# A change to a kernel

A Trainium2 kernel in Tile. Each change is traced through the code before it is run; then its result is given, and at the end why.

## The inputs

From the reference program:

~~~python
D_MODEL = 1024
BATCH = 1
SEQ = 1024
DEPTH = 1
CHUNK = 64
HEAD_DIM = 64
RWKV_WIDTH = D_MODEL // 2
RWKV_HEADS = RWKV_WIDTH // HEAD_DIM
SC_WIDTH = D_MODEL // 4
SC_KERNEL = 3
CF_WIDTH = D_MODEL // 4
CF_KERNEL = 31
MIX_WIDTH = RWKV_WIDTH + SC_WIDTH + CF_WIDTH
IN_WIDTH = 3 * RWKV_WIDTH + 3 * SC_WIDTH + 2 * CF_WIDTH
DECAY_RANK = 64
ICLR_RANK = 64
GATE_RANK = 128
FFN_HIDDEN = ((8 * D_MODEL + 3 * 256 - 1) // (3 * 256)) * 256
NORM_EPS = 1e-6
LN_EPS = 1e-5
GN_EPS = 64e-5
kernel_name = "hymba_rwkv7_shortconv_conformer_trunk"
_drawn_inputs = setup_inputs
def setup_inputs(seed: int = 0) -> dict:
    key = jax.random.key(seed)
    ks = iter(jax.random.split(key, 40))
    nrm = lambda shape, s: jax.random.normal(next(ks), shape, jnp.float32) * s
    unif = lambda shape: jax.random.uniform(next(ks), shape, jnp.float32)
    L = DEPTH
    return {
        "x": nrm((BATCH, SEQ, D_MODEL), 1.0),
        "w_in": nrm((L, D_MODEL, IN_WIDTH), D_MODEL ** -0.5),
        "mu_rkv": unif((L, 3 * RWKV_WIDTH)),
        "mu_wag": unif((L, 3, D_MODEL)),
        "w0": nrm((L, RWKV_WIDTH), 0.5),
        "w1": nrm((L, D_MODEL, DECAY_RANK), D_MODEL ** -0.5),
        "w2": nrm((L, DECAY_RANK, RWKV_WIDTH), 0.5 * DECAY_RANK ** -0.5),
        "a0": nrm((L, RWKV_WIDTH), 0.5),
        "a1": nrm((L, D_MODEL, ICLR_RANK), D_MODEL ** -0.5),
        "a2": nrm((L, ICLR_RANK, RWKV_WIDTH), 0.5 * ICLR_RANK ** -0.5),
        "g1": nrm((L, D_MODEL, GATE_RANK), D_MODEL ** -0.5),
        "g2": nrm((L, GATE_RANK, RWKV_WIDTH), GATE_RANK ** -0.5),
        "k_k": 0.85 + nrm((L, RWKV_WIDTH), 0.05),
        "k_a": 1.0 + nrm((L, RWKV_WIDTH), 0.05),
        "r_k": nrm((L, RWKV_HEADS, HEAD_DIM), 0.1),
        "lnx_g": 1.0 + nrm((L, RWKV_WIDTH), 0.05),
        "lnx_b": nrm((L, RWKV_WIDTH), 0.01),
        "sc_conv_w": nrm((L, SC_KERNEL, SC_WIDTH), SC_KERNEL ** -0.5),
        "cf_conv_w": nrm((L, CF_KERNEL, CF_WIDTH), CF_KERNEL ** -0.5),
        "cf_conv_b": nrm((L, CF_WIDTH), 0.01),
        "cf_ln_g": 1.0 + nrm((L, CF_WIDTH), 0.05),
        "cf_ln_b": nrm((L, CF_WIDTH), 0.01),
        "w_o": nrm((L, MIX_WIDTH, D_MODEL), MIX_WIDTH ** -0.5),
        "w_gate": nrm((L, D_MODEL, FFN_HIDDEN), D_MODEL ** -0.5),
        "w_up": nrm((L, D_MODEL, FFN_HIDDEN), D_MODEL ** -0.5),
        "w_down": nrm((L, FFN_HIDDEN, D_MODEL), FFN_HIDDEN ** -0.5),
        "pre_mix_g": 1.0 + nrm((L, D_MODEL), 0.05),
        "post_mix_g": 1.0 + nrm((L, D_MODEL), 0.05),
        "pre_ffn_g": 1.0 + nrm((L, D_MODEL), 0.05),
        "post_ffn_g": 1.0 + nrm((L, D_MODEL), 0.05),
    }
def setup_inputs(seed=0):
    import zlib
    import numpy as np
    out = dict(_drawn_inputs(seed))
    spreads = {}
    factors = {'k_k': 64.0,
     'lnx_b': 21.553,
     'cf_conv_b': 7.924,
     'cf_ln_g': 2.705,
     'cf_ln_b': 22.234,
     'w1': 3.142,
     'w2': 3.128,
     'k_a': 3.255,
     'lnx_g': 4.107}
    for name, (base, spread) in spreads.items():
        noise = np.random.default_rng([zlib.crc32(name.encode()), seed]).standard_normal(out[name].shape)
        drawn = base * np.exp(spread * noise) if base else spread * noise
        out[name] = __import__('jax').numpy.asarray(drawn.astype(out[name].dtype))
    for name, factor in factors.items():
        out[name] = (out[name] * factor).astype(out[name].dtype)
    return out
~~~

## The kernel

This version passes the check below. Parts that the changes do not touch are left out, as marked.

~~~python
import math
from contextlib import ExitStack
import concourse.bass as bass
import concourse.tile as tile
from concourse import mybir
from concourse._compat import with_exitstack
F32 = mybir.dt.float32
F32R = mybir.dt.float32r
AF = mybir.ActivationFunctionType
ALU = mybir.AluOpType
AX = mybir.AxisListType
PSUM = bass.MemoryType.PSUM
DRAM = bass.MemoryType.DRAM
T = 1024
D = 1024
H = 512
NH = T // H
KT = D // 128
HID = 2816
NHID = HID // 128
KAP = math.exp(-0.5)
C_ID, C_TRI, C_BONES, C_CEN, C_LN = 0, 128, 256, 384, 512
C_MSTR, C_MINC, C_MOFF, C_I64, C_TT0, C_BIND, C_BM, C_MSEL = 640, 704, 768, 832, 896, 1152, 1154, 1156
C_N = 1158
FILL = 0.45
WB = 4
LOW = 0
V_MU, V_A0, V_KK, V_KA, V_RK, V_LG, V_LB = 0, 12, 16, 20, 24, 28, 32
V_SC, V_CFW, V_CFB, V_CFG, V_CFLB, V_PRE, V_PREF, V_WAG = 36, 42, 104, 106, 108, 110, 118, 126
V_N = 150
@with_exitstack
def tile_hymba_trunk(ctx, tc, x, w_in, vecs, w_l, w2a, a2, g2, w_o, w_gate, w_up, w_down,
                     gains, consts, out):
    nc = tc.nc
    te, ve, sc, gp, sy = nc.tensor, nc.vector, nc.scalar, nc.gpsimd, nc.sync
    cp = ctx.enter_context(tc.tile_pool(name="const", bufs=1))
    dr = ctx.enter_context(tc.tile_pool(name="scratch", bufs=1, space=DRAM))
    tp = ctx.enter_context(tc.tile_pool(name="acts", bufs=2))
    wp = ctx.enter_context(tc.tile_pool(name="weights", bufs=2))
    mp = ctx.enter_context(tc.tile_pool(name="work", bufs=1))
    sp = ctx.enter_context(tc.tile_pool(name="small", bufs=3))
    pA = ctx.enter_context(tc.tile_pool(name="pA", bufs=2, space=PSUM))
    pB = ctx.enter_context(tc.tile_pool(name="pB", bufs=4, space=PSUM))
    pS = ctx.enter_context(tc.tile_pool(name="pS", bufs=1, space=PSUM))
    cst = cp.tile([128, C_N], F32, name="cst")
    sy.dma_start(out=cst, in_=consts)
    vec = cp.tile([128, V_N], F32, name="vec")
    sy.dma_start(out=vec, in_=vecs)
    neg_half = cp.tile([128, 1], F32, name="neg_half")
    gp.memset(neg_half, -0.5)
    ident = cst[:, C_ID:C_ID + 128]
    def v1(col):
        return vec[:, col:col + 1]
    RING = {"e": 4, "ez": 4, "ld": 5, "am": 3, "AT": 1, "bv": 3, "sh": 2,  "RT": 3, "Vtok": 3, "Lo": 2, "Atok": 2,
            "Td": 1, "Nb": 1, "ZA": 4, "AKB": 2, "KB": 1, "Mg": 1, "yz": 1, "QM": 1, "Ac": 1, "Tc": 1, "tm": 1, "TT": 2}
    def wt(name, tag, shape, dtype=F32):
        return mp.tile(shape, dtype, name=name, tag=tag, bufs=RING[tag])
    ycat = dr.tile([D, T], F32, name="ycat")
    x1d = dr.tile([T, D], F32, name="x1d")
    mixd = [[[dr.tile([128, H], F32, name=f"mix{g}_{p}_{h}") for h in range(NH)] for p in range(4)] for g in range(5)]
    sgd = [dr.tile([H, 512], F32, name=f"sgd{h}") for h in range(NH)]
    def split(raw, hi, lo):
        sc.copy(hi, raw)
        ve.tensor_tensor(out=lo, in0=raw, in1=hi.bitcast(F32), op=ALU.subtract)
    def wsplit(raw, shape):
        hi = wp.tile(shape, F32R, name="whi", tag="whi", bufs=WB)
        lo = wp.tile(shape, F32R, name="wlo", tag="wlo", bufs=WB)
        split(raw, hi, lo)
        return hi, lo
    def weight(src):
        parts = []
        with tc.high_priority():
            for q in range(2):
                raw = wp.tile([128, 4, 128], F32, name="wraw", tag="wraw", bufs=3)
                sy.dma_start(out=raw, in_=src[:, 4 * q:4 * q + 4, :])
                parts.append(wsplit(raw, [128, 4, 128]))
        return parts
    def mm_unit(ps, w, act, stop=True):
        for k in range(KT):
            hi, lo = w[k // 4]
            mm3(ps, hi[:, k % 4, :], lo[:, k % 4, :], act[:, 0, k, :], act[:, 1, k, :], k == 0, stop and k == KT - 1)
            yield 0.65
    def mm3(ps, lhi, llo, rhi, rlo, start, stop):
        te.matmul(ps, lhsT=lhi, rhs=rhi, start=start, stop=False)
        te.matmul(ps, lhsT=lhi, rhs=rlo, start=False, stop=False)
        te.matmul(ps, lhsT=llo, rhs=rhi, start=False, stop=stop)
    def rsqrt_rows(pool, ssq, n, name):
        var = pool.tile([128, 1], F32, name=name + "v", tag="rsv")
        ve.tensor_scalar(out=var, in0=ssq, scalar1=1.0 / n, scalar2=1e-6, op0=ALU.mult, op1=ALU.add)
        rs = pool.tile([128, 1], F32, name=name + "r", tag="rsr")
        gp.tensor_tensor(out=rs, in0=var, in1=neg_half, op=ALU.pow)
        return rs
    def transpose_split(rows, gcol, hi, lo):
        for k in range(KT):
            pt = pB.tile([128, H], F32, name="pt", tag="b")
            for j in range(4):
                te.transpose(pt[:, j * 128:(j + 1) * 128], rows[j][:, k * 128:(k + 1) * 128], ident)
            sc.activation(hi[:, k, :], pt, AF.Copy, scale=v1(gcol + k))
            ve.scalar_tensor_tensor(out=lo[:, k, :], in0=pt, scalar=v1(gcol + k), in1=hi[:, k, :].bitcast(F32),
                                    op0=ALU.mult, op1=ALU.subtract)
    hT = []
    for h in range(NH):
        rows = []
        for j in range(4):
# ... lines 105 to 108 left out
            ssq = sp.tile([128, 1], F32, name="ssq", tag="ssq")
# ... lines 110 to 113 left out
        hh = tp.tile([128, 2, KT, H], F32R, name="hT", tag="T")
        transpose_split(rows, V_PRE, hh[:, 0], hh[:, 1])
        hT.append(hh)
    def t2(name, tag="e", w=H):
        return wt(name, tag, [128, w])
    def yz(name, shape):
        return wt(name, "yz", shape)
    def pb(name):
        return pB.tile([128, H], F32, name=name, tag="b")
    omu = mp.tile([128, 12], F32, name="omu")
    ve.tensor_scalar(out=omu, in0=vec[:, V_MU:V_MU + 12], scalar1=-1.0, scalar2=1.0, op0=ALU.mult, op1=ALU.add)
    oka = mp.tile([128, 4], F32, name="oka")
    ve.tensor_scalar(out=oka, in0=vec[:, V_KA:V_KA + 4], scalar1=-1.0, scalar2=1.0, op0=ALU.mult, op1=ALU.add)
    def unit(w, h, name, box):
        ps = pA.tile([128, H], F32, name=name, tag="a")
        yield from mm_unit(ps, w, hT[h])
        box.append(ps)
    def shift_tile(name, prev, n, tag="sh"):
        t = t2(name, tag, H + n)
        if prev is None:
            gp.memset(t[:, 0:n], 0.0)
        else:
            gp.tensor_copy(out=t[:, 0:n], in_=prev[:, H:H + n])
        return t
    def row_rstd(sqs, rhs, nrhs, scale, eps, name, floor=False, tag="e"):
        pn = pS.tile([128, 4, nrhs], F32, name=name + "p", tag="s")
# ... lines 140 to 143 left out
        va = sp.tile([128, 4, nrhs], F32, name=name + "v", tag="va")
        if floor:
            ve.tensor_scalar(out=va, in0=pn, scalar1=eps, scalar2=None, op0=ALU.max)
        else:
            ve.tensor_scalar(out=va, in0=pn, scalar1=scale, scalar2=eps, op0=ALU.mult, op1=ALU.add)
        rs = sp.tile([128, 4, nrhs], F32, name=name + "r", tag="rs")
        gp.tensor_tensor(out=rs, in0=va, in1=neg_half.unsqueeze(2).to_broadcast([128, 4, nrhs]), op=ALU.pow)
        rx = t2(name + "x", tag)
        gp.tensor_copy(out=rx.rearrange("p (j q c) -> p j q c", j=4, q=nrhs),
                       in_=rs.unsqueeze(3).to_broadcast([128, 4, nrhs, 128 // nrhs]))
        return rx
    def bcast_rows(rx, name):
        pr = pb(name)
        for j in range(4):
            te.transpose(pr[:, j * 128:(j + 1) * 128], rx[:, j * 128:(j + 1) * 128], ident)
        return pr
    cfa = [[None, None], [None, None]]
    def cf_group(i):
        vals = []
        wv = weight(w_in[18 + i])
        for h in range(NH):
            box = []
            yield from unit(wv, h, "pv", box)
            t = t2("cfv", "am")
            sc.copy(t, box[0])
            vals.append(t)
        wg = weight(w_in[20 + i])
        u = None
        for h in range(NH):
            box = []
            yield from unit(wg, h, "pg", box)
            sg = t2("cfs")
            sc.activation(sg, box[0], AF.Sigmoid)
            prev = u
            u = mp.tile([128, H + 30], F32, name="cfu", tag=("ZA", "AKB")[i], bufs=RING[("ZA", "AKB")[i]])
            if prev is None:
                gp.memset(u[:, 0:30], 0.0)
            else:
                gp.tensor_copy(out=u[:, 0:30], in_=prev[:, H:H + 30])
            ve.tensor_tensor(out=u[:, 30:], in0=vals[h], in1=sg, op=ALU.mult)
            taps.append(cf_taps(i, h, u))
    def cf_taps(i, h, u):
        acc = t2("cfa", "ld")
        ve.tensor_scalar(out=acc, in0=u[:, 0:H], scalar1=v1(V_CFW + i * 31), scalar2=v1(V_CFB + i),
                         op0=ALU.mult, op1=ALU.add)
        for q in range(1, 31):
            ve.scalar_tensor_tensor(out=acc, in0=u[:, q:q + H], scalar=v1(V_CFW + i * 31 + q), in1=acc,
                                    op0=ALU.mult, op1=ALU.add)
            yield
        cfa[i][h] = acc
    taps = []
    def tap():
        while taps:
            if next(taps[0], 1) is None:
                return
            taps.pop(0)
    def cf_units():
        for i in range(2):
            yield from cf_group(i)
    def cf_norm(h):
        pm = pb("cfm")
        for i in range(2):
            te.matmul(pm, lhsT=cst[:, C_LN:C_LN + 128], rhs=cfa[i][h], start=(i == 0), stop=(i == 1))
        sqs = []
        for i in range(2):
            xc = cfa[i][h]
            ve.tensor_tensor(out=xc, in0=xc, in1=pm, op=ALU.subtract)
            sq = t2("cfq")
            sc.activation(sq, xc, AF.Square)
            sqs.append(sq)
        pr = bcast_rows(row_rstd(sqs, cst[:, C_LN:C_LN + 2], 2, 1.0, 1e-5, "cfr"), "cfb")
        for i in range(2):
            xc = cfa[i][h]
            ve.tensor_tensor(out=xc, in0=xc, in1=pr, op=ALU.mult)
            z = t2("cfz")
            sc.activation(z, xc, AF.Identity, scale=v1(V_CFG + i), bias=v1(V_CFLB + i))
            s = t2("cfg")
            sc.activation(s, xc, AF.Sigmoid, scale=v1(V_CFG + i), bias=v1(V_CFLB + i))
            gp.tensor_tensor(out=z, in0=z, in1=s, op=ALU.mult)
            sy.dma_start(out=ycat[768 + i * 128:896 + i * 128, h * H:(h + 1) * H], in_=z)
    def lora():
        w2s = wt("w2s", "AT", [65, 512])
        sy.dma_start(out=w2s, in_=w2a)
        a2s = wt("a2s", "Td", [128, 512])
        sy.dma_start(out=a2s[64:128, :], in_=a2)
        g2s = wt("g2s", "Lo", [128, 512])
        sy.dma_start(out=g2s, in_=g2)
        for j in range(2):
            raw = wt("lraw", "yz", [128, KT, 128])
            sy.dma_start(out=raw, in_=w_l[j])
            wb = wt("lwb", "Mg", [128, KT, 128])
            wag = vec[:, V_WAG:V_WAG + 24].rearrange("p (m k) -> p m k", m=3)
            parts = [(0, 0, 64), (1, 64, 128)] if j == 0 else [(2, 0, 128)]
            for m, a, b in parts:
                gp.tensor_tensor(out=wb[:, :, a:b], in0=raw[:, :, a:b],
                                 in1=wag[:, m, :].unsqueeze(2).to_broadcast([128, KT, b - a]), op=ALU.mult)
            wa = raw
            gp.tensor_tensor(out=wa, in0=raw, in1=wb, op=ALU.subtract)
            sh = []
            for src in (wb, wa):
                ws = [wsplit(src[:, 4 * q:4 * q + 4, :], [128, 4, 128]) for q in range(2)]
                for h in range(NH):
                    box = []
                    yield from unit(ws, h, "pl", box)
                    if src is wb:
                        t = shift_tile("lsh", sh[0] if h else None, 1, "ez")
                        sc.copy(t[:, 1:H + 1], box[0])
                        sh.append(t)
                        continue
                    z = t2("lz", "am")
                    ve.tensor_tensor(out=z, in0=box[0], in1=sh[h][:, 0:H], op=ALU.add)
                    if j == 0:
                        zw = wt("zw", "am", [65, H])
                        gp.memset(zw[64:65, :], 1.0)
                        sc.activation(zw[0:64, :], z[0:64, :], AF.Tanh)
                        for q in range(4):
                            pw = pb("pw")
                            te.matmul(pw, lhsT=zw[:, q * 128:(q + 1) * 128], rhs=w2s, start=True, stop=True)
                            o = t2("sgo", "ez")
                            sc.activation(o, pw, AF.Sigmoid)
                            gp.dma_start(out=sgd[h][q * 128:(q + 1) * 128, :], in_=o)
                        for p in range(4):
                            pa_ = pb("pa_")
                            te.matmul(pa_, lhsT=a2s[64:128, p * 128:(p + 1) * 128], rhs=z[64:128, :],
                                      start=True, stop=True)
                            o = t2("ao", "ez")
                            sc.activation(o, pa_, AF.Sigmoid, bias=v1(V_A0 + p))
                            gp.dma_start(out=mixd[3][p][h], in_=o)
                    else:
                        sc.activation(z, z, AF.Sigmoid)
                        for p in range(4):
                            pg = pb("pg")
                            te.matmul(pg, lhsT=g2s[:, p * 128:(p + 1) * 128], rhs=z, start=True, stop=True)
                            o = t2("go", "ez")
                            sc.copy(o, pg)
                            gp.dma_start(out=mixd[4][p][h], in_=o)
    def rkv_units(p):
        for g in (1, 0, 2):
            w = weight(w_in[g * 4 + p])
            prev = None
            col = g * 4 + p
            for h in range(NH):
                box = []
                yield from unit(w, h, "prkv", box)
                raw = shift_tile("prw", prev, 1)
                prev = raw
                sc.copy(raw[:, 1:H + 1], box[0])
                t = t2("pm", "am")
                sc.activation(t, box[0], AF.Copy, scale=omu[:, col:col + 1])
                m = t2("m", "am")
                ve.scalar_tensor_tensor(out=m, in0=raw[:, 0:H], scalar=v1(V_MU + col), in1=t,
                                        op0=ALU.mult, op1=ALU.add)
                gp.dma_start(out=mixd[g][p][h], in_=m)
                yield 0.65
    def sc_units(i):
        cv = []
        w = weight(w_in[14 + i])
        for h in range(NH):
            box = []
            yield from unit(w, h, "psc", box)
            cc = t2("scc", "am")
            sc.copy(cc, box[0])
            cv.append(cc)
        w = weight(w_in[16 + i])
        u = None
        for h in range(NH):
            box = []
            yield from unit(w, h, "psu", box)
            u = shift_tile("scu", u, 2)
            ve.tensor_tensor(out=u[:, 2:H + 2], in0=box[0], in1=cv[h], op=ALU.mult)
            acc = cv[h]
            wc = V_SC + i * 3
            ve.tensor_scalar(out=acc, in0=u[:, 0:H], scalar1=v1(wc), scalar2=None, op0=ALU.mult)
            for q in (1, 2):
                ve.scalar_tensor_tensor(out=acc, in0=u[:, q:q + H], scalar=v1(wc + q), in1=acc,
                                        op0=ALU.mult, op1=ALU.add)
        w = weight(w_in[12 + i])
        for h in range(NH):
            box = []
            yield from unit(w, h, "psb", box)
            ve.tensor_tensor(out=cv[h], in0=box[0], in1=cv[h], op=ALU.mult)
            sy.dma_start(out=ycat[512 + i * 128:640 + i * 128, h * H:(h + 1) * H], in_=cv[h])
# ... lines 326 to 329 left out
    def tt4(j):
        return slice(j * 128, (j + 1) * 128)
    def c64(t):
        return t.rearrange("p (c t) -> p c t", t=64)
    class Unit:
        def __init__(self, p, h):
            self.p, self.h = p, h
            self.pc = slice(p * 128, (p + 1) * 128)
        def ld(self, name, src, tag="ld"):
            t = t2(name, tag)
            sy.dma_start(out=t, in_=src)
            return t
        def s0(self):
            p, h = self.p, self.h
            self.sg = t2("sg", "ld")
            sy.dma_start(out=self.sg.rearrange("p (j c) -> p j c", j=4),
                         in_=sgd[h].rearrange("(j p) c -> p j c", p=128)[:, :, self.pc])
            self.k = self.ld("k", mixd[1][p][h])
            self.a = self.ld("a", mixd[3][p][h])
            self.r = self.ld("r", mixd[0][p][h])
            self.v = self.ld("v", mixd[2][p][h])
        def s1(self):
            p, h = self.p, self.h
            sg, k, a, r, v = self.sg, self.k, self.a, self.r, self.v
            RT = self.RT = t2("RT", "RT")
# ... lines 355 to 360 left out
            E = self.E = sp.tile([128, 8, 65], F32, name="E", tag="E", bufs=1)
# ... lines 362 to 373 left out
            KB = self.KB = wt("KB", "KB", [128, 2, H])
# ... lines 375 to 377 left out
            Pc = self.Pc = sp.tile([128, 8], F32, name="Pc", tag="Pc")
# ... lines 379 to 385 left out
            AT = self.AT = t2("AT", "AT")
# ... lines 387 to 398 left out
        def s2(self):
            AT, KB, RT = self.AT, self.KB, self.RT
            AKB = self.AKB = wt("AKB", "AKB", [128, 2, 4, 2, 64])
# ... lines 402 to 413 left out
            AB = AKB.rearrange("p j c q s -> p (j c) q s")[:, :, 1, :]
# ... lines 415 to 422 left out
            TT = self.TT = wt("TT", "TT", [128, 8, 32])
            gp.tensor_copy(out=TT.rearrange("p a b -> p (a b)"), in_=cst[:, C_TT0:C_TT0 + 256])
            yield 0
            LT = self.LT = wt("LT", "Lo", [128, 2, 4, 64])
# ... lines 427 to 435 left out
            ZA = self.ZA = [wt("ZA", "ZA", [128, 4, 2, 128]) for _ in range(2)]
# ... lines 437 to 459 left out
            yield 0
        def s3(self):
            Mg, TT = self.Mg, self.TT
            tm = wt("tm", "tm", [128, 8, 32])
            for t in range(1, 32):
                ni = t // 4 + 1
                ve.tensor_tensor(out=tm[:, 0:ni, 0:t + 1], in0=TT[:, 0:ni, 0:t + 1],
                                 in1=Mg[:, t, 0:t + 1].unsqueeze(1).to_broadcast([128, ni, t + 1]), op=ALU.mult)
                ve.tensor_reduce(out=TT[:, 0:ni, t:t + 1], in_=tm[:, 0:ni, 0:t + 1], axis=AX.X, op=ALU.add)
                if t % 2 == 0:
                    yield 1.0
            Tc = wt("Tc", "Tc", [128, 8, 32])
            ve.transpose(out=Tc.rearrange("p n (i q) -> p i n q", q=4), in_=TT.rearrange("p a b -> p (a b)"))
            Td = self.Td = wt("Td", "Td", [128, 2, 4, 64])
            gp.tensor_tensor(out=Td.rearrange("p j c (b s) -> p (j c) b s", b=2),
                             in0=Tc.unsqueeze(2).to_broadcast([128, 8, 2, 32]),
                             in1=cst[:, C_MSEL:C_MSEL + 2].unsqueeze(1).unsqueeze(3).to_broadcast([128, 8, 2, 32]),
                             op=ALU.mult)
            yield 3.0
        def apply(self, lhs, rhs, name, group=False):
            res = []
            for jh in range(2):
                ps = pb(name)
                for c in range(8):
                    te.matmul(ps[hs[c % 2], (c // 2) * 128:(c // 2 + 1) * 128],
                              lhsT=lhs(jh, c // 2, hs[c % 2]), rhs=rhs(jh, c // 2, hs[c % 2]),
                              start=not group or c < 2, stop=True, skip_group_check=group)
                res.append(ps.rearrange("p (a b) -> p a b", a=4))
            return res
        def s4(self):
# ... lines 490 to 499 left out
            Z = yz("Z", [128, 2, 4, 128])
# ... lines 501 to 514 left out
            QM = self.QM = wt("QM", "QM", [128, 2, 4, 2, 64])
# ... lines 516 to 543 left out
        def s6(self):
            p, h, QM, Pc, Nb = self.p, self.h, self.QM, self.Pc, self.Nb
            if h == 0:
                S = sp.tile([128, 64], F32, name="S", tag="S", bufs=2)
                gp.memset(S, 0.0)
            else:
                S = state[p]
            pya = pS.tile([128, H], F32, name="pya", tag="ya", bufs=1)
            for c in range(8):
                q = c // 2
                yc = slice(c * 64, (c + 1) * 64)
                ps = pS.tile([128, 64], F32, name="pst", tag="s", bufs=1)
                for jh in range(2):
                    te.matmul(ps[hs[jh], :], lhsT=cst[hs[jh], C_I64:C_I64 + 64], rhs=Nb[hs[jh], q, c % 2, :],
                              start=True, stop=False)
                for jh in range(2):
                    te.matmul(ps[hs[jh], :], lhsT=QM[hs[jh], c % 2, q, 1, :], rhs=S[hs[jh], :],
                              start=False, stop=True)
                Sn = sp.tile([128, 64], F32, name="S", tag="S", bufs=2)
                sc.activation(Sn, ps, AF.Copy, scale=Pc[:, c:c + 1])
                for jh in range(2):
                    te.matmul(pya[hs[jh], yc], lhsT=S[hs[jh], :], rhs=QM[hs[jh], c % 2, q, 0, :],
                              start=True, stop=True)
                S = Sn
                yield 0.65
            state[p] = S
            y = t2("y", "ez")
            ve.tensor_tensor(out=y, in0=pya, in1=self.Yb, op=ALU.add)
            g = self.ld("g", mixd[4][p][h], "ez")
            sq2 = t2("sq2", "ez")
            sc.activation(sq2, y, AF.Square)
            yield 1.3
            rx = row_rstd([sq2], cst[:, C_BIND:C_BIND + 2], 2, 1.0 / 64, 64e-5, "gn", tag="ez")
            yield 3.0
            prs = bcast_rows(rx, "prs")
            ve.tensor_tensor(out=y, in0=y, in1=prs, op=ALU.mult)
            ve.scalar_tensor_tensor(out=y, in0=y, scalar=v1(V_LG + p), in1=self.bv, op0=ALU.mult, op1=ALU.add)
            ve.scalar_tensor_tensor(out=y, in0=y, scalar=v1(V_LB + p), in1=g, op0=ALU.add, op1=ALU.mult)
            sy.dma_start(out=ycat[self.pc, h * H:(h + 1) * H], in_=y)
            yield 0
    def drain(g):
        for _ in g:
            pass
    done = [0]
    def filler_gen():
        for p in range(1, 4):
            yield from rkv_units(p)
            done[0] = p
        for i in range(2):
            yield from sc_units(i)
    def low(g):
        while True:
            with tc.high_priority(offset=-LOW):
                c = next(g, None)
            if c is None:
                return
            yield c
    filler = low(filler_gen())
    debt = [0.0]
    def fill(x):
        debt[0] += x * FILL
        while debt[0] > 0:
            c = next(filler, None)
            if c is None:
                debt[0] = 0.0
                return
            debt[0] -= c
    def need_rkv(p):
        while done[0] < p and next(filler, None) is not None:
            pass
    def weave(*gens):
        live = list(gens)
        while live:
            for g in list(live):
                c = next(g, None)
                if c is None:
                    live.remove(g)
                elif c:
                    fill(c)
    def drain_taps(g):
        for _ in g:
            tap()
    drain_taps(cf_units())
    drain_taps(lora())
    drain_taps(rkv_units(0))
    while taps:
        tap()
    for h in range(NH):
        cf_norm(h)
    units = [Unit(p, h) for p in range(4) for h in range(NH)]
    units[0].s0()
    weave(units[0].s1())
    def chain(*gens):
        for g in gens:
            yield from g
    drain(units[0].s2())
    for n, u in enumerate(units):
        gens = [u.s3()]
        if n:
            gens.append(chain(units[n - 1].s4(), units[n - 1].s6()))
        if n + 1 < len(units):
            nx = units[n + 1]
            need_rkv(nx.p)
            nx.s0()
            gens.append(chain(nx.s1(), nx.s2()))
        weave(*gens)
    weave(chain(units[-1].s4(), units[-1].s6()))
    drain(filler)
    gain = []
    for i, tag in ((0, "QM"), (1, "yz")):
        g = wt("gain", tag, [128, D])
        gp.dma_start(out=g, in_=gains[i:i + 1, :].to_broadcast([128, D]))
        gain.append(g)
    KORD = [4, 5, 6, 7, 0, 1, 2, 3]
    def load_y(h):
        yy = tp.tile([128, 2, KT, H], F32R, name="yT", tag="T")
        for k in KORD:
            raw = wp.tile([128, H], F32, name="wraw", tag="wraw", bufs=3)
            sy.dma_start(out=raw, in_=ycat[k * 128:(k + 1) * 128, h * H:(h + 1) * H])
            split(raw, yy[:, 0, k, :], yy[:, 1, k, :])
        return yy
    WO = ["ld"] * 5 + ["e"] * 4 + ["am"] * 3 + ["RT"] * 3 + ["bv"] * 3 + ["Vtok"] * 3 + ["Lo"] * 2 + ["AT"] + \
        ["Atok"] * 2 + ["ez"] * 4 + ["Td"] + ["sh"] * 2
    wo = {}
    def load_wo(dh):
        for k in KORD:
            raw = wp.tile([128, H], F32, name="wraw", tag="wraw", bufs=3)
            sy.dma_start(out=raw, in_=w_o[k * 128:(k + 1) * 128, dh * H:(dh + 1) * H])
            hi = wt("wohi", WO.pop(0), [128, H], F32R)
            lo = wt("wolo", WO.pop(0), [128, H], F32R)
            split(raw, hi, lo)
            wo[k, dh] = (hi, lo)
    yT = [load_y(0)]
    load_wo(0)
    load_wo(1)
    yT.append(load_y(1))
    hT2 = []
    for h in range(NH):
        rows = []
        for j in range(4):
            t0 = h * H + j * 128
            pms = []
            x1 = wt("x1", "AKB", [128, D])
            ssq = sp.tile([128, 2], F32, name="ssm", tag="ssm")
            pp, tg = ((pA, "a"), (pB, "b"))[j % 2]
            for dh in range(2):
                pm = pp.tile([128, H], F32, name="pmx", tag=tg)
                ds = slice(dh * H, (dh + 1) * H)
                for k in KORD:
                    mm3(pm, yT[h][:, 0, k, j * 128:(j + 1) * 128], yT[h][:, 1, k, j * 128:(j + 1) * 128],
                        wo[k, dh][0], wo[k, dh][1], k == KORD[0], k == KORD[-1])
                sc.activation(x1[:, ds], pm, AF.Square, accum_out=ssq[:, dh:dh + 1])
                pms.append(pm)
            ss = sp.tile([128, 1], F32, name="ss1", tag="ss1")
            ve.tensor_tensor(out=ss, in0=ssq[:, 0:1], in1=ssq[:, 1:2], op=ALU.add)
            rs = rsqrt_rows(sp, ss, D, "mx")
            xt = wt("xt", ("KB", "Mg")[j % 2], [128, D])
            sy.dma_start(out=xt, in_=x[t0:t0 + 128, :])
            for dh in range(2):
                ds = slice(dh * H, (dh + 1) * H)
                ve.scalar_tensor_tensor(out=x1[:, ds], in0=pms[dh], scalar=rs, in1=gain[0][:, ds],
                                        op0=ALU.mult, op1=ALU.mult)
            gp.tensor_tensor(out=x1, in0=x1, in1=xt, op=ALU.add)
            sy.dma_start(out=x1d[t0:t0 + 128, :], in_=x1)
            xs = wt("xs", "ZA", [128, D])
            ss2 = sp.tile([128, 1], F32, name="ss2", tag="ss2")
            sc.activation(xs, x1, AF.Square, accum_out=ss2)
            rs2 = rsqrt_rows(sp, ss2, D, "x1")
            ve.tensor_scalar(out=xs, in0=x1, scalar1=rs2, scalar2=None, op0=ALU.mult)
            rows.append(xs)
        hh = tp.tile([128, 2, KT, H], F32R, name="h2T", tag="T")
        transpose_split(rows, V_PREF, hh[:, 0], hh[:, 1])
        hT2.append(hh)
    ACC = (["ld"] * 5 + ["e"] * 4 + ["ez"] * 4 + ["Lo"] * 2 + ["sh"])
    acc = {}
    for i in range(8):
        for dh in range(2):
            acc[i, dh] = wt("acc", ACC[2 * i + dh], [128, H])
    FT = ["ZA"] * 4 + ["AKB"] * 2 + ["KB", "Mg"]
    XT = ["RT"] * 3 + ["Atok"] * 2 + ["Td", "AT"]
    DW = {"dhi": "bv", "dlo": "Vtok"}
    nf = 0
    for hb in range(NHID // 2):
        fs = []
        for j in range(2):
            wg = weight(w_gate[hb * 2 + j])
            wu = weight(w_up[hb * 2 + j])
            ss = []
            def gate(h):
                pg = pA.tile([128, H], F32, name="pg", tag="a")
                for _ in mm_unit(pg, wg, hT2[h]):
                    pass
                s = wt("s", "am", [128, H])
                sc.activation(s, pg, AF.Sigmoid)
                ve.tensor_tensor(out=s, in0=pg, in1=s, op=ALU.mult)
                ss.append(s)
            def up(h):
                s = ss[h]
                pu = pA.tile([128, H], F32, name="pu", tag="a")
                for _ in mm_unit(pu, wu, hT2[h]):
                    pass
                ve.tensor_tensor(out=s, in0=pu, in1=s, op=ALU.mult)
                f = wt("f", FT[len(fs) + 4 * (hb % 2)], [128, 2, H], F32R)
                split(s, f[:, 0, :], f[:, 1, :])
                fs.append(f)
# ... lines 749 to 756 left out
        for dh in range(2):
            for j in range(2):
                with tc.high_priority():
                    raw = wp.tile([128, H], F32, name="wraw", tag="wraw", bufs=3)
# ... lines 761 to 769 left out
        def down(i, dh):
            h, jj = i // 4, i % 4
            pd = pB.tile([128, H], F32, name="pd", tag="b")
            for j in range(2):
                f = fs[j * 2 + h]
                mm3(pd, f[:, 0, jj * 128:(jj + 1) * 128], f[:, 1, jj * 128:(jj + 1) * 128],
                    wd[j, dh][0], wd[j, dh][1], j == 0, j == 1)
            a = acc[i, dh]
            if hb == 0:
                sc.copy(a, pd)
            else:
                ve.tensor_tensor(out=a, in0=pd, in1=a, op=ALU.add)
# ... lines 782 to 786 left out
        for i in range(8):
            ssq = sp.tile([128, 2], F32, name="ssm", tag="ssm")
# ... lines 789 to 797 left out
            ss = sp.tile([128, 1], F32, name="ss1", tag="ss1")
# ... lines 799 to 826 left out
def kernel(**inputs):
# ... lines 828 to 833 left out
    def cols(a):
        a = np.asarray(a).reshape(-1, a.shape[-1] // 128, 128)
        return a.transpose(2, 0, 1).reshape(128, -1)
    def colblocks(w):
        n = w.shape[1] // 128
        return np.ascontiguousarray(w.reshape(KT, 128, n, 128).transpose(2, 1, 0, 3))
    vecs = np.concatenate(
        [cols(g["mu_rkv"]), cols(g["a0"]), cols(g["k_k"]), cols(g["k_a"]), cols(g["r_k"].reshape(1, 512)),
         cols(g["lnx_g"]), cols(g["lnx_b"]),
         g["sc_conv_w"][0].reshape(3, 2, 128).transpose(2, 1, 0).reshape(128, 6),
         g["cf_conv_w"][0].reshape(31, 2, 128).transpose(2, 1, 0).reshape(128, 62),
         cols(g["cf_conv_b"]), cols(g["cf_ln_g"]), cols(g["cf_ln_b"]), cols(g["pre_mix_g"]), cols(g["pre_ffn_g"]),
# ... lines 846 to 856 left out
    for name, a in feeds:
        a = np.ascontiguousarray(a)
        arrays[f"in_{name}"] = a
        args.append(nc.dram_tensor(f"in_{name}", a.shape, _mybir.dt.from_np(a.dtype), kind="ExternalInput").ap())
    args.append(nc.dram_tensor("out_0", (T, D), F32, kind="ExternalOutput").ap())
# ... lines 862 to 866 left out
~~~

## The check

Each version is built for the chip and then run in the instruction-level simulator with its race detector on. The run must end, and the outputs must be finite and agree with the reference within bounds. A version can fail by a data race, a semaphore race, a deadlock, NaN or inf, wrong values, a read of memory that it has not written, or a refusal by the build. The simulator fills memory that was never written with NaN and refuses most reads of bytes that still belong to an earlier tile. Tile gives a tile its slot at its first write; tiles of one tag take their slots in the order in which the code first writes them, while other ready work may be reordered; a deadlock over slots is found when the kernel is built.

## Change 1, to the kernel above

~~~diff
--- before.py
+++ after.py
@@ -1,5 +1,5 @@
 import math
-from contextlib import ExitStack
+from contextlib import ExitStack, nullcontext
 import concourse.bass as bass
 import concourse.tile as tile
 from concourse import mybir
@@ -22,7 +22,7 @@
 C_ID, C_TRI, C_BONES, C_CEN, C_LN = 0, 128, 256, 384, 512
 C_MSTR, C_MINC, C_MOFF, C_I64, C_TT0, C_BIND, C_BM, C_MSEL = 640, 704, 768, 832, 896, 1152, 1154, 1156
 C_N = 1158
-FILL = 0.45
+RATES = [1.5, 0.8, 0.5, 0.5, 0.5, 0.5, 0.5, 0.5, 0.5, 1.5]
 WB = 4
 LOW = 0
 V_MU, V_A0, V_KK, V_KA, V_RK, V_LG, V_LB = 0, 12, 16, 20, 24, 28, 32
@@ -43,9 +43,9 @@
     pB = ctx.enter_context(tc.tile_pool(name="pB", bufs=4, space=PSUM))
     pS = ctx.enter_context(tc.tile_pool(name="pS", bufs=1, space=PSUM))
     cst = cp.tile([128, C_N], F32, name="cst")
-    sy.dma_start(out=cst, in_=consts)
+    gp.dma_start(out=cst, in_=consts)
     vec = cp.tile([128, V_N], F32, name="vec")
-    sy.dma_start(out=vec, in_=vecs)
+    gp.dma_start(out=vec, in_=vecs)
     neg_half = cp.tile([128, 1], F32, name="neg_half")
     gp.memset(neg_half, -0.5)
     ident = cst[:, C_ID:C_ID + 128]
@@ -67,9 +67,9 @@
         lo = wp.tile(shape, F32R, name="wlo", tag="wlo", bufs=WB)
         split(raw, hi, lo)
         return hi, lo
-    def weight(src):
+    def weight(src, ahead=True):
         parts = []
-        with tc.high_priority():
+        with tc.high_priority() if ahead else nullcontext():
             for q in range(2):
                 raw = wp.tile([128, 4, 128], F32, name="wraw", tag="wraw", bufs=3)
                 sy.dma_start(out=raw, in_=src[:, 4 * q:4 * q + 4, :])
@@ -160,7 +160,7 @@
     cfa = [[None, None], [None, None]]
     def cf_group(i):
         vals = []
-        wv = weight(w_in[18 + i])
+        wv = weight(w_in[18 + i], i > 0)
         for h in range(NH):
             box = []
             yield from unit(wv, h, "pv", box)
@@ -183,7 +183,7 @@
             ve.tensor_tensor(out=u[:, 30:], in0=vals[h], in1=sg, op=ALU.mult)
             taps.append(cf_taps(i, h, u))
     def cf_taps(i, h, u):
-        acc = t2("cfa", "ld")
+        acc = t2("cfa", ("Vtok", "bv")[i])
         ve.tensor_scalar(out=acc, in0=u[:, 0:H], scalar1=v1(V_CFW + i * 31), scalar2=v1(V_CFB + i),
                          op0=ALU.mult, op1=ALU.add)
         for q in range(1, 31):
@@ -200,6 +200,10 @@
     def cf_units():
         for i in range(2):
             yield from cf_group(i)
+    def cf_norms():
+        for h in range(NH):
+            cf_norm(h)
+            yield 2.0
     def cf_norm(h):
         pm = pb("cfm")
         for i in range(2):
@@ -221,62 +225,63 @@
             sc.activation(s, xc, AF.Sigmoid, scale=v1(V_CFG + i), bias=v1(V_CFLB + i))
             gp.tensor_tensor(out=z, in0=z, in1=s, op=ALU.mult)
             sy.dma_start(out=ycat[768 + i * 128:896 + i * 128, h * H:(h + 1) * H], in_=z)
-    def lora():
-        w2s = wt("w2s", "AT", [65, 512])
-        sy.dma_start(out=w2s, in_=w2a)
-        a2s = wt("a2s", "Td", [128, 512])
-        sy.dma_start(out=a2s[64:128, :], in_=a2)
-        g2s = wt("g2s", "Lo", [128, 512])
-        sy.dma_start(out=g2s, in_=g2)
-        for j in range(2):
-            raw = wt("lraw", "yz", [128, KT, 128])
-            sy.dma_start(out=raw, in_=w_l[j])
-            wb = wt("lwb", "Mg", [128, KT, 128])
-            wag = vec[:, V_WAG:V_WAG + 24].rearrange("p (m k) -> p m k", m=3)
-            parts = [(0, 0, 64), (1, 64, 128)] if j == 0 else [(2, 0, 128)]
-            for m, a, b in parts:
-                gp.tensor_tensor(out=wb[:, :, a:b], in0=raw[:, :, a:b],
-                                 in1=wag[:, m, :].unsqueeze(2).to_broadcast([128, KT, b - a]), op=ALU.mult)
-            wa = raw
-            gp.tensor_tensor(out=wa, in0=raw, in1=wb, op=ALU.subtract)
-            sh = []
-            for src in (wb, wa):
-                ws = [wsplit(src[:, 4 * q:4 * q + 4, :], [128, 4, 128]) for q in range(2)]
-                for h in range(NH):
-                    box = []
-                    yield from unit(ws, h, "pl", box)
-                    if src is wb:
-                        t = shift_tile("lsh", sh[0] if h else None, 1, "ez")
-                        sc.copy(t[:, 1:H + 1], box[0])
-                        sh.append(t)
-                        continue
-                    z = t2("lz", "am")
-                    ve.tensor_tensor(out=z, in0=box[0], in1=sh[h][:, 0:H], op=ALU.add)
-                    if j == 0:
-                        zw = wt("zw", "am", [65, H])
-                        gp.memset(zw[64:65, :], 1.0)
-                        sc.activation(zw[0:64, :], z[0:64, :], AF.Tanh)
-                        for q in range(4):
-                            pw = pb("pw")
-                            te.matmul(pw, lhsT=zw[:, q * 128:(q + 1) * 128], rhs=w2s, start=True, stop=True)
-                            o = t2("sgo", "ez")
-                            sc.activation(o, pw, AF.Sigmoid)
-                            gp.dma_start(out=sgd[h][q * 128:(q + 1) * 128, :], in_=o)
-                        for p in range(4):
-                            pa_ = pb("pa_")
-                            te.matmul(pa_, lhsT=a2s[64:128, p * 128:(p + 1) * 128], rhs=z[64:128, :],
-                                      start=True, stop=True)
-                            o = t2("ao", "ez")
-                            sc.activation(o, pa_, AF.Sigmoid, bias=v1(V_A0 + p))
-                            gp.dma_start(out=mixd[3][p][h], in_=o)
-                    else:
-                        sc.activation(z, z, AF.Sigmoid)
-                        for p in range(4):
-                            pg = pb("pg")
-                            te.matmul(pg, lhsT=g2s[:, p * 128:(p + 1) * 128], rhs=z, start=True, stop=True)
-                            o = t2("go", "ez")
-                            sc.copy(o, pg)
-                            gp.dma_start(out=mixd[4][p][h], in_=o)
+    def lora(j):
+        if j == 0:
+            w2s = wt("w2s", "AT", [65, 512])
+            sy.dma_start(out=w2s, in_=w2a)
+            a2s = wt("a2s", "Td", [128, 512])
+            sy.dma_start(out=a2s[64:128, :], in_=a2)
+        else:
+            g2s = wt("g2s", "Nb", [128, 512])
+            sy.dma_start(out=g2s, in_=g2)
+        raw = wt("lraw", "yz", [128, KT, 128])
+        sy.dma_start(out=raw, in_=w_l[j])
+        wb = wt("lwb", "QM", [128, KT, 128])
+        wag = vec[:, V_WAG:V_WAG + 24].rearrange("p (m k) -> p m k", m=3)
+        parts = [(0, 0, 64), (1, 64, 128)] if j == 0 else [(2, 0, 128)]
+        for m, a, b in parts:
+            gp.tensor_tensor(out=wb[:, :, a:b], in0=raw[:, :, a:b],
+                             in1=wag[:, m, :].unsqueeze(2).to_broadcast([128, KT, b - a]), op=ALU.mult)
+        wa = raw
+        gp.tensor_tensor(out=wa, in0=raw, in1=wb, op=ALU.subtract)
+        sh = []
+        for src in (wb, wa):
+            ws = [wsplit(src[:, 4 * q:4 * q + 4, :], [128, 4, 128]) for q in range(2)]
+            for h in range(NH):
+                box = []
+                yield from unit(ws, h, "pl", box)
+                if src is wb:
+                    t = shift_tile("lsh", sh[0] if h else None, 1, "ez")
+                    sc.copy(t[:, 1:H + 1], box[0])
+                    sh.append(t)
+                    continue
+                z = t2("lz", "am")
+                ve.tensor_tensor(out=z, in0=box[0], in1=sh[h][:, 0:H], op=ALU.add)
+                if j == 0:
+                    zw = wt("zw", "am", [65, H])
+                    gp.memset(zw[64:65, :], 1.0)
+                    sc.activation(zw[0:64, :], z[0:64, :], AF.Tanh)
+                    for q in range(4):
+                        pw = pb("pw")
+                        te.matmul(pw, lhsT=zw[:, q * 128:(q + 1) * 128], rhs=w2s, start=True, stop=True)
+                        o = t2("sgo", "ez")
+                        sc.activation(o, pw, AF.Sigmoid)
+                        gp.dma_start(out=sgd[h][q * 128:(q + 1) * 128, :], in_=o)
+                    for p in range(4):
+                        pa_ = pb("pa_")
+                        te.matmul(pa_, lhsT=a2s[64:128, p * 128:(p + 1) * 128], rhs=z[64:128, :],
+                                  start=True, stop=True)
+                        o = t2("ao", "ez")
+                        sc.activation(o, pa_, AF.Sigmoid, bias=v1(V_A0 + p))
+                        gp.dma_start(out=mixd[3][p][h], in_=o)
+                else:
+                    sc.activation(z, z, AF.Sigmoid)
+                    for p in range(4):
+                        pg = pb("pg")
+                        te.matmul(pg, lhsT=g2s[:, p * 128:(p + 1) * 128], rhs=z, start=True, stop=True)
+                        o = t2("go", "ez")
+                        sc.copy(o, pg)
+                        gp.dma_start(out=mixd[4][p][h], in_=o)
     def rkv_units(p):
         for g in (1, 0, 2):
             w = weight(w_in[g * 4 + p])
@@ -581,89 +586,24 @@
             ve.scalar_tensor_tensor(out=y, in0=y, scalar=v1(V_LB + p), in1=g, op0=ALU.add, op1=ALU.mult)
             sy.dma_start(out=ycat[self.pc, h * H:(h + 1) * H], in_=y)
             yield 0
-    def drain(g):
-        for _ in g:
-            pass
-    done = [0]
-    def filler_gen():
-        for p in range(1, 4):
-            yield from rkv_units(p)
-            done[0] = p
-        for i in range(2):
-            yield from sc_units(i)
-    def low(g):
-        while True:
-            with tc.high_priority(offset=-LOW):
-                c = next(g, None)
-            if c is None:
-                return
-            yield c
-    filler = low(filler_gen())
-    debt = [0.0]
-    def fill(x):
-        debt[0] += x * FILL
-        while debt[0] > 0:
-            c = next(filler, None)
-            if c is None:
-                debt[0] = 0.0
-                return
-            debt[0] -= c
-    def need_rkv(p):
-        while done[0] < p and next(filler, None) is not None:
-            pass
-    def weave(*gens):
-        live = list(gens)
-        while live:
-            for g in list(live):
-                c = next(g, None)
-                if c is None:
-                    live.remove(g)
-                elif c:
-                    fill(c)
-    def drain_taps(g):
-        for _ in g:
-            tap()
-    drain_taps(cf_units())
-    drain_taps(lora())
-    drain_taps(rkv_units(0))
-    while taps:
-        tap()
-    for h in range(NH):
-        cf_norm(h)
-    units = [Unit(p, h) for p in range(4) for h in range(NH)]
-    units[0].s0()
-    weave(units[0].s1())
-    def chain(*gens):
-        for g in gens:
-            yield from g
-    drain(units[0].s2())
-    for n, u in enumerate(units):
-        gens = [u.s3()]
-        if n:
-            gens.append(chain(units[n - 1].s4(), units[n - 1].s6()))
-        if n + 1 < len(units):
-            nx = units[n + 1]
-            need_rkv(nx.p)
-            nx.s0()
-            gens.append(chain(nx.s1(), nx.s2()))
-        weave(*gens)
-    weave(chain(units[-1].s4(), units[-1].s6()))
-    drain(filler)
     gain = []
-    for i, tag in ((0, "QM"), (1, "yz")):
-        g = wt("gain", tag, [128, D])
-        gp.dma_start(out=g, in_=gains[i:i + 1, :].to_broadcast([128, D]))
-        gain.append(g)
+    def load_gains():
+        for i, tag in ((0, "QM"), (1, "yz")):
+            g = wt("gain", tag, [128, D])
+            gp.dma_start(out=g, in_=gains[i:i + 1, :].to_broadcast([128, D]))
+            gain.append(g)
     KORD = [4, 5, 6, 7, 0, 1, 2, 3]
-    def load_y(h):
-        yy = tp.tile([128, 2, KT, H], F32R, name="yT", tag="T")
-        for k in KORD:
+    yT = []
+    def load_y(h, ks):
+        if len(yT) == h:
+            yT.append(tp.tile([128, 2, KT, H], F32R, name="yT", tag="T"))
+        for k in ks:
             raw = wp.tile([128, H], F32, name="wraw", tag="wraw", bufs=3)
             sy.dma_start(out=raw, in_=ycat[k * 128:(k + 1) * 128, h * H:(h + 1) * H])
-            split(raw, yy[:, 0, k, :], yy[:, 1, k, :])
-        return yy
-    WO = ["ld"] * 5 + ["e"] * 4 + ["am"] * 3 + ["RT"] * 3 + ["bv"] * 3 + ["Vtok"] * 3 + ["Lo"] * 2 + ["AT"] + \
-        ["Atok"] * 2 + ["ez"] * 4 + ["Td"] + ["sh"] * 2
+            split(raw, yT[h][:, 0, k, :], yT[h][:, 1, k, :])
+            yield 0.3
+    WO = ["ld"] * 5 + ["e"] * 4 + ["am"] * 3 + ["RT"] * 2 + ["bv"] * 2 + ["Vtok"] * 2 + ["Lo"] * 1 + ["AT"] + \
+        ["Atok"] * 1 + ["sh"] * 2 + ["ez"] * 4 + ["Td"] + ["Nb"] + ["RT", "bv", "Vtok", "Lo", "Atok"]
     wo = {}
     def load_wo(dh):
         for k in KORD:
@@ -673,12 +613,9 @@
             lo = wt("wolo", WO.pop(0), [128, H], F32R)
             split(raw, hi, lo)
             wo[k, dh] = (hi, lo)
-    yT = [load_y(0)]
-    load_wo(0)
-    load_wo(1)
-    yT.append(load_y(1))
+            yield 0.3
     hT2 = []
-    for h in range(NH):
+    def out_half(h):
         rows = []
         for j in range(4):
             t0 = h * H + j * 128
@@ -692,6 +629,7 @@
                 for k in KORD:
                     mm3(pm, yT[h][:, 0, k, j * 128:(j + 1) * 128], yT[h][:, 1, k, j * 128:(j + 1) * 128],
                         wo[k, dh][0], wo[k, dh][1], k == KORD[0], k == KORD[-1])
+                    yield 0.65
                 sc.activation(x1[:, ds], pm, AF.Square, accum_out=ssq[:, dh:dh + 1])
                 pms.append(pm)
             ss = sp.tile([128, 1], F32, name="ss1", tag="ss1")
@@ -714,6 +652,80 @@
         hh = tp.tile([128, 2, KT, H], F32R, name="h2T", tag="T")
         transpose_split(rows, V_PREF, hh[:, 0], hh[:, 1])
         hT2.append(hh)
+    def out_load():
+        load_gains()
+        yield from load_y(0, KORD[:-1])
+        yield from load_wo(0)
+        yield from load_wo(1)
+    def drain(g):
+        for _ in g:
+            pass
+    done = [0]
+    def filler_gen():
+        yield from lora(1)
+        for p in range(1, 4):
+            yield from rkv_units(p)
+            done[0] = p
+        for i in range(2):
+            yield from sc_units(i)
+    filler = filler_gen()
+    rate = [0.0]
+    debt = [0.0]
+    def fill(x):
+        debt[0] += x * rate[0]
+        while debt[0] > 0:
+            c = next(filler, None)
+            if c is None:
+                debt[0] = 0.0
+                return
+            debt[0] -= c
+    def need_rkv(p):
+        while done[0] < p and next(filler, None) is not None:
+            pass
+    def weave(*gens):
+        live = list(gens)
+        while live:
+            for g in list(live):
+                c = next(g, None)
+                if c is None:
+                    live.remove(g)
+                elif c:
+                    fill(c)
+    def drain_taps(g):
+        for _ in g:
+            tap()
+    def chain(*gens):
+        for g in gens:
+            yield from g
+    drain_taps(cf_units())
+    drain_taps(lora(0))
+    drain_taps(rkv_units(0))
+    units = [Unit(p, h) for p in range(4) for h in range(NH)]
+    units[0].s0()
+    while taps:
+        tap()
+    rate[0] = RATES[0]
+    weave(chain(units[0].s1(), cf_norms(), units[0].s2()))
+    for n, u in enumerate(units):
+        rate[0] = RATES[n + 1]
+        gens = [u.s3()]
+        if n:
+            gens.append(chain(units[n - 1].s4(), units[n - 1].s6()))
+        if n + 1 < len(units):
+            nx = units[n + 1]
+            need_rkv(nx.p)
+            nx.s0()
+            gens.append(chain(nx.s1(), nx.s2()))
+        else:
+            filler = chain(filler, out_load())
+        weave(*gens)
+    drain(filler)
+    rate[0] = RATES[9]
+    filler = chain(load_y(0, KORD[-1:]), out_half(0))
+    weave(chain(units[-1].s4(), units[-1].s6()))
+    drain(filler)
+    drain(load_y(1, KORD))
+    drain(out_half(1))
     ACC = (["ld"] * 5 + ["e"] * 4 + ["ez"] * 4 + ["Lo"] * 2 + ["sh"])
     acc = {}
     for i in range(8):
~~~

### Trace

1. The hunks in order.
- Import: adds `nullcontext`.
- Rates: `FILL` becomes `RATES`, ten entries.
- `cst` and `vec` loads move from the sync to the gpsimd queue.
- `weight` gets `ahead`; the first cf weight is no longer hoisted.
- `cfa` tiles move from tag `ld` to `Vtok` (i=0) and `bv` (i=1), three slots each.
- `cf_norms` wraps `cf_norm` with yields.
- `lora(j)` is split; `g2s` moves from `Lo` to `Nb`, `lwb` from `Mg` to `QM`.
- The driver moves below the output projection. `load_gains`, `load_y`, `load_wo` and `out_half` become functions or generators. `WO` is reordered and includes `Nb`.
- The new driver puts `lora(1)` in the filler, `out_load()` behind it at the last unit, and `out_half(0)` beside the last `s4`/`s6`.

2. Constants loads. `gp.dma_start(out=cst, in_=consts)` has equal dtypes on both sides and moves DRAM to SBUF, legal from the gpsimd queue. Readers are ordered by Tile's semaphores on the tile. `weight(..., i > 0)` alters priority only. `KAP` and the other names stay defined, and the printed users of `FILL` now read `rate[0]`.

3. The cf accumulators. Vtok holds cfa[0][0] and cfa[0][1], and bv holds cfa[1][0] and cfa[1][1]; each tag has one slot left. They stay live until `cf_norms`, which is chained after `units[0].s1()`. Part of `s1` is left out, so how many `bv` or `Vtok` tiles it writes is not visible; one of each would fit. The taps are finished by `while taps: tap()` before `cf_norms`, so `cfa[i][h]` is filled in. This place gives no printed fault.

4. `lora(1)` as filler. Is `g2s` in `Nb`, or `lwb` in `QM`, still needed when unit 0's `s4` wants those single slots? At n=1 `nx` is units[2] with p=1, and `need_rkv(nx.p)` pulls the filler until `done[0]` is 1. That passes the whole of `lora(1)` and `rkv_units(1)`. Only afterwards does `weave` start `units[0].s4()`. So both are issued in full first, and mixd[4] is written before unit 0's `s6` reads it. `lora(0)` has run before `units[0].s0()`, so `sgd` and mixd[3] are filled too. Shapes: `g2s` has 512 floats and `lwb` 1024, which equals QM's 2*4*2*64. The suspicion is closed by `need_rkv`.

5. Indices. `rate[0] = RATES[n + 1]` runs 1 to 8, and then 9 is used. `filler = chain(filler, out_load())` evaluates the old generator as an argument, and `fill` reads the enclosing variable, so the new chain is seen. `load_y(0, KORD[-1:])` finds len(yT)==1 and reuses the tile.

6. Data order of `load_y(0, ...)`. The first seven blocks are 4,5,6,7,0,1,2. Blocks 4 and 5 come from `sc_units`, ahead in the chain; 6 and 7 from `cf_norm`; 0 to 2 from units 0, 2 and 4, all issued by n=5. Block 3 for h=0 comes from units[6], whose `s6` is in the n=7 weave, and it is loaded after that weave. Correct reads in code order.

7. Tag `T`, two slots: hT0, hT1, yT0, h2T0, yT1, h2T1. h2T0 takes hT1's slot, yT1 takes yT0's after `out_half(0)`, and h2T1 takes yT1's. No cycle arises here.

8. Now the tags that `out_load` takes. It starts during the n=7 weave or, at the latest, in the `drain(filler)` after it. Either way all of it is issued before `weave(chain(units[-1].s4(), units[-1].s6()))`. Does the last unit still need any of those slots?
- `load_gains` writes `wt("gain", "QM", ...)`; RING gives `"QM": 1`.
- `units[7].s4()` later asks `self.QM = wt("QM", "QM", ...)`. By order within the tag it gets the slot only when gain[0] is released.
- gain[0] is last read by `in1=gain[0][:, ds]` in `out_half(1)`.

9. Following that wait. `out_half(1)` multiplies `yT[1]`, filled by `load_y(1, KORD)`. Its k=3 block reads ycat[384:512, 512:1024]. That block is written by units[7] (p=3, h=1) at the end of `s6`: `sy.dma_start(out=ycat[self.pc, h * H:(h + 1) * H], in_=y)`. `y` needs `pya`, whose matmul reads `rhs=QM[hs[jh], c % 2, q, 0, :]`. So QM of unit 7 waits for gain[0]'s release, which waits for `out_half(1)`, which waits for unit 7's ycat block, which waits for QM. The circle is closed.

10. Is the same true of `yz`? `s4` writes `Z = yz("Z", ...)` in one slot, after gain[1] has taken it. If gain[1]'s reads are in the final stage (its lines are left out), it is held even longer. This is a second likely circle.

11. The `WO` list. Counting: ld 1-5, e 6-9, am 10-12, RT 13-14, bv 15-16, Vtok 17-18, Lo 19, AT 20, Atok 21, sh 22-23, ez 24-27, Td 28, Nb 29, RT 30, bv 31, Vtok 32. Two `load_wo` calls pop 32 entries, so all four `ez` slots go to `wo` tiles, as does the only `Nb`. Their last readers are the `mm3` calls of `out_half(1)`. Unit 7's `s6` then wants `y = t2("y", "ez")`, a further tile of a four-slot ring. It waits for `out_half(1)`, which waits for this very `y` in ycat. A third circle, wholly in printed lines and independent of QM.

12. Could reordering save it? Tiles of one tag are first written in code order, so `y` cannot overtake the `wo` tiles, nor QM of unit 7 overtake gain[0]. The rates only shift when `out_load` starts; `drain(filler)` forces it to finish first. No schedule avoids the circle.

13. PSUM beside it. `out_half(0)` holds up to two `b` tiles for odd j while `apply` holds two, and four slots exist. No further circle is found there.

14. Weighing. Steps 9 and 11 are certain on every schedule, and a slot deadlock is found at the build, before any value or race could show. The forecast is that the build stops with a deadlock over the slots of `QM`, `ez` and their companions.

Verdict before the run: it deadlocks (chance of passing: 3 in 100).

### Result

The version deadlocked.

~~~text
DeadlockException: Deadlock detected!
Tile xt_6817 (needed by I-6818, InstDMACopy from kernel.py::639) is waiting for a slot of tag 'KB' of pool 'work' (bufs=1); all of that tag's slots are held by xt_6570.
Tile xt_6891 (needed by I-6892, InstDMACopy from kernel.py::639) is waiting for a slot of tag 'Mg' of pool 'work' (bufs=1); all of that tag's slots are held by xt_6723.
Tile QM_6056 (needed by I-6075, InstTensorTensor from kernel.py::531) is waiting for a slot of tag 'QM' (without tag= or offset=, a tile's tag is its name) of pool 'work' (bufs=1); all of that tag's slots are held by gain_5995.
Tile pst_6231 (needed by I-6232, InstMatmult from kernel.py::562) is waiting for a slot of tag 's' of pool 'pS' (bufs=1); all of that tag's slots are held by pst_6200.
Tile wolo_6126 (needed by I-6128, InstTensorTensor from kernel.py::64) is waiting for a slot of tag 'RT' of pool 'work' (bufs=3); all of that tag's slots are held by RT_4687, RT_5319, wohi_6125.
Tile wolo_6172 (needed by I-6174, InstTensorTensor from kernel.py::64) is waiting for a slot of tag 'bv' of pool 'work' (bufs=3); all of that tag's slots are held by bv_4854, bv_5482, wohi_6171.
Tile pmx_6739 (needed by I-6740, InstMatmult from kernel.py::84) is waiting for a slot of tag 'a' of pool 'pA' (bufs=2); all of that tag's slots are held by pmx_6390, pmx_6475.
Tile wraw_6240 (needed by I-6241, InstDMACopy from kernel.py::611) is waiting for a slot of tag 'wraw' (without tag= or offset=, a tile's tag is its name) of pool 'weights' (bufs=3); all of that tag's slots are held by wraw_6123, wraw_6169, wraw_6225.
Tile wohi_6227 (needed by I-6229, InstTensorCopy from kernel.py::63) is waiting for a slot of tag 'ez' of pool 'work' (bufs=4); all of that tag's slots are held by Yb_6130, wohi_6221, wolo_6212, wolo_6222.
If the tiles on a line above must be live at the same time, raise bufs= for their tag or give some of them another tag.
  line 874, in kernel: with _tile.TileContext(nc) as tc:
~~~

## Trying a fix

Steps 8 and 11 found it. gain_5995 holds the one QM slot that QM_6056 needs, and wohi_6221, wolo_6212 and wolo_6222 hold ez beside Yb_6130. The numbering puts QM_6056 before later load_wo tiles, so it is likely units[6]'s: the circle starts one unit earlier than traced.

~~~diff
--- before.py
+++ after.py
@@ -589,5 +589,5 @@
     gain = []
     def load_gains():
-        for i, tag in ((0, "QM"), (1, "yz")):
+        for i, tag in ((0, "Mg"), (1, "yz")):
             g = wt("gain", tag, [128, D])
             gp.dma_start(out=g, in_=gains[i:i + 1, :].to_broadcast([128, D]))
@@ -603,6 +603,6 @@
             split(raw, yT[h][:, 0, k, :], yT[h][:, 1, k, :])
             yield 0.3
-    WO = ["ld"] * 5 + ["e"] * 4 + ["am"] * 3 + ["RT"] * 2 + ["bv"] * 2 + ["Vtok"] * 2 + ["Lo"] * 1 + ["AT"] + \
-        ["Atok"] * 1 + ["sh"] * 2 + ["ez"] * 4 + ["Td"] + ["Nb"] + ["RT", "bv", "Vtok", "Lo", "Atok"]
+    WO = ["ld"] * 5 + ["e"] * 4 + ["am"] * 3 + ["RT"] * 3 + ["bv"] * 2 + ["Vtok"] * 3 + ["Lo"] * 2 + ["AT"] + \
+        ["Atok"] * 2 + ["sh"] * 2 + ["Td"]
     wo = {}
     def load_wo(dh):
@@ -610,6 +610,10 @@
             raw = wp.tile([128, H], F32, name="wraw", tag="wraw", bufs=3)
             sy.dma_start(out=raw, in_=w_o[k * 128:(k + 1) * 128, dh * H:(dh + 1) * H])
-            hi = wt("wohi", WO.pop(0), [128, H], F32R)
-            lo = wt("wolo", WO.pop(0), [128, H], F32R)
+            if WO:
+                hi = wt("wohi", WO.pop(0), [128, H], F32R)
+                lo = wt("wolo", WO.pop(0), [128, H], F32R)
+            else:
+                hi = wp.tile([128, H], F32R, name="wohi", tag="whi", bufs=WB)
+                lo = wp.tile([128, H], F32R, name="wolo", tag="wlo", bufs=WB)
             split(raw, hi, lo)
             wo[k, dh] = (hi, lo)
@@ -636,5 +640,5 @@
             ve.tensor_tensor(out=ss, in0=ssq[:, 0:1], in1=ssq[:, 1:2], op=ALU.add)
             rs = rsqrt_rows(sp, ss, D, "mx")
-            xt = wt("xt", ("KB", "Mg")[j % 2], [128, D])
+            xt = wt("xt", "KB", [128, D])
             sy.dma_start(out=xt, in_=x[t0:t0 + 128, :])
             for dh in range(2):
@@ -655,5 +659,4 @@
     def out_load():
         load_gains()
-        yield from load_y(0, KORD[:-1])
         yield from load_wo(0)
         yield from load_wo(1)
@@ -718,10 +721,12 @@
             gens.append(chain(nx.s1(), nx.s2()))
         else:
-            filler = chain(filler, out_load())
+            filler = chain(filler, load_y(0, KORD[:-1]))
         weave(*gens)
     drain(filler)
+    drain(units[-1].s4())
+    drain(out_load())
     rate[0] = RATES[9]
     filler = chain(load_y(0, KORD[-1:]), out_half(0))
-    weave(chain(units[-1].s4(), units[-1].s6()))
+    weave(units[-1].s6())
     drain(filler)
     drain(load_y(1, KORD))
~~~

After the last s4 only s6 still writes work tiles, all in ez; it reads QM, Nb, bv and Yb. WO now avoids those slots: 28 entries plus two whi/wlo pairs make 32. gain[0] sits in Mg, free after s3, and xt keeps KB. So `out_half(0)` waits on no `work` slot in the last `s6`, whose `prs` may then follow it in `b`. The risk is a left-out line that reads gain[0] late, or a hidden value fault. Chance of passing: 83 in 100.

The patched version passed the check.

The run confirms that the build no longer deadlocks over slots and that the outputs agree, in the simulator and not on a chip. It is a cure. It gives up some of the change: `load_wo` leaves the n=7 trip, and `out_half(0)` is woven with the last `s6` only. gain[1] in `yz` is now loaded after the last `s4` too, so that no `Z` comes behind it; no run tested that part alone.

## Why change 1 failed

The rule is the check's: tiles of one tag are first written in code order. A borrowed slot must therefore not wait, through its last reader, for a later tile of the same tag that can get no other slot. Before the change, the gains and `load_wo` stood after `drain(filler)`, with every unit already issued, so no unit tile came behind them.

On a chip. The build stops while the instructions are being ordered, so no program exists and nothing reaches a chip.

The trace in hindsight. The forecast was right. Steps 8, 9 and 11 decided it, and they hold. They follow unit 7; the tile numbers suggest that unit 6, woven in the n=7 trip, blocks first, and step 8 did not test that unit.

Step 11 counts correctly: `WO` has 34 entries, 32 are popped, and four are `ez`. The patched version has no `ez` or `Nb` in `WO`. Step 10 rested on left-out lines; the run did not name `yz`, and the patched version writes gain[1] only after the last `s4`. Steps 3 and 4 partly rested on left-out lines; the patched version keeps both placements and passes.

To carry over. When a load is moved ahead of work still to be issued, list for each borrowed tag its slots, the borrower's last reader, and every later tile of that tag. If that reader depends on one of those tiles, and no other slot of the tag can come free for it, the slots deadlock.
